# A change to a kernel

A Trainium2 kernel in Tile. Each change is traced through the code before it is run; then its result is given, and at the end why.

## The inputs

From the reference program:

~~~python
D_MODEL = 1024
BATCH = 1
SEQ = 2048
DEPTH = 1
D_MIX = D_MODEL
ATTN_WIDTH = D_MIX // 2
SSM_WIDTH = D_MIX - ATTN_WIDTH
QK_NOPE_DIM = 128
QK_ROPE_DIM = 64
V_HEAD_DIM = 128
N_ATTN_HEADS = ATTN_WIDTH // V_HEAD_DIM
Q_RANK = D_MODEL // 4
KV_RANK = D_MODEL // 8
ROPE_THETA = 10000.0
Q_BLOCK = 128
SSM_GROUP_CH = 16
SSM_GROUPS = SSM_WIDTH // SSM_GROUP_CH
SSM_STATE = 64
DT_MIN = 1e-3
DT_MAX = 1e-1
EPS = 1e-6
SPLITS = (Q_RANK, KV_RANK, QK_ROPE_DIM, ATTN_WIDTH, SSM_WIDTH, SSM_WIDTH)
D_IN = sum(SPLITS)
kernel_name = "hymba_mla_s5_sandwich_encoder"
_drawn_inputs = setup_inputs
def setup_inputs(seed: int = 0) -> dict:
    key = jax.random.key(seed)
    ks = jax.random.split(key, 24)
    f32 = jnp.float32
    L, G, P, H = DEPTH, SSM_GROUPS, SSM_STATE, SSM_GROUP_CH
    def nrm(k, shape, std):
        return jax.random.normal(k, shape, f32) * std
    def gain(k, n):
        return 1.0 + 0.05 * jax.random.normal(k, (L, n), f32)
    x = jax.random.normal(ks[0], (BATCH, SEQ, D_MODEL), f32)
    inc = jax.random.randint(ks[1], (BATCH, SEQ), 1, 3, dtype=jnp.int32)
    positions = jnp.cumsum(inc, axis=1, dtype=jnp.int32) - 1
    n_idx = jnp.arange(P, dtype=f32)
    lam_re = -0.5 + 0.01 * jax.random.normal(ks[2], (L, 2, G, P), f32)
    lam_im = math.pi * n_idx + 0.01 * jax.random.normal(ks[3], (L, 2, G, P), f32)
    log_dt = jax.random.uniform(ks[4], (L, 2, G), f32, math.log(DT_MIN), math.log(DT_MAX))
    return {
        "x": x,
        "positions": positions,
        "pre_norm_g": gain(ks[5], D_MODEL),
        "w_in": nrm(ks[6], (L, D_MODEL, D_IN), D_MODEL ** -0.5),
        "q_norm_g": gain(ks[7], Q_RANK),
        "w_uq": nrm(ks[8], (L, Q_RANK, N_ATTN_HEADS * (QK_NOPE_DIM + QK_ROPE_DIM)), Q_RANK ** -0.5),
        "kv_norm_g": gain(ks[9], KV_RANK),
        "w_ukv": nrm(ks[10], (L, KV_RANK, N_ATTN_HEADS * (QK_NOPE_DIM + V_HEAD_DIM)), KV_RANK ** -0.5),
        "attn_out_g": gain(ks[11], ATTN_WIDTH),
        "s5_lam_re": lam_re,
        "s5_lam_im": lam_im,
        "s5_log_dt": log_dt,
        "s5_b_re": nrm(ks[12], (L, 2, G, P, H), (2.0 * H) ** -0.5),
        "s5_b_im": nrm(ks[13], (L, 2, G, P, H), (2.0 * H) ** -0.5),
        "s5_c_re": nrm(ks[14], (L, 2, G, H, P), (2.0 * P) ** -0.5),
        "s5_c_im": nrm(ks[15], (L, 2, G, H, P), (2.0 * P) ** -0.5),
        "s5_d": nrm(ks[16], (L, SSM_WIDTH), 1.0),
        "w_glu": nrm(ks[17], (L, SSM_WIDTH, SSM_WIDTH), SSM_WIDTH ** -0.5),
        "b_glu": nrm(ks[18], (L, SSM_WIDTH), 0.02),
        "ssm_out_g": gain(ks[19], SSM_WIDTH),
        "w_out": nrm(ks[20], (L, D_MIX, D_MODEL), D_MIX ** -0.5),
        "post_norm_g": gain(ks[21], D_MODEL),
    }
def setup_inputs(seed=0):
    import zlib
    import numpy as np
    out = dict(_drawn_inputs(seed))
    spreads = {}
    factors = {'s5_lam_re': 200.0,
     'b_glu': 8.0,
     'ssm_out_g': 9.221,
     'q_norm_g': 4.24,
     'attn_out_g': 4.163,
     's5_log_dt': 22.216,
     's5_b_re': 29.328,
     's5_b_im': 29.008,
     's5_c_re': 29.104,
     's5_c_im': 29.056,
     's5_lam_im': 8.0}
    for name, (base, spread) in spreads.items():
        noise = np.random.default_rng([zlib.crc32(name.encode()), seed]).standard_normal(out[name].shape)
        drawn = base * np.exp(spread * noise) if base else spread * noise
        out[name] = __import__('jax').numpy.asarray(drawn.astype(out[name].dtype))
    for name, factor in factors.items():
        out[name] = (out[name] * factor).astype(out[name].dtype)
    return out
~~~

## The kernel

This version passes the check below. Parts that the changes do not touch are left out, as marked.

~~~python
import math
from contextlib import ExitStack
import numpy as np
import concourse.bass as bass
import concourse.tile as tile
from concourse import mybir
from concourse.masks import make_identity
from concourse._compat import with_exitstack
F32 = mybir.dt.float32
F32R = mybir.dt.float32r
BF16 = mybir.dt.bfloat16
I32 = mybir.dt.int32
AF = mybir.ActivationFunctionType
ALU = mybir.AluOpType
AX = mybir.AxisListType
PSUM = bass.MemoryType.PSUM
DRAM = bass.MemoryType.DRAM
P = 128
SEQ = 2048
DM = 1024
KD = DM // P
NT = SEQ // P
NH = 4
QR = 256
ROPE = 64
HALF = ROPE // 2
NZ = 448
NG = 32
GH = 16
T = 8
NC = SEQ // T
EPS = 1e-6
SCALE = (128 + 64) ** -0.5
MAGIC = 1.5 * 2.0 ** 23
TWO_PI = 2.0 * math.pi
# ... lines 36 to 41 left out
GELU_C = math.sqrt(2.0 / math.pi)
GELU_A = 0.044715
BUDGET = 1800
MANUAL = {mybir.EngineType.PE, mybir.EngineType.Activation, mybir.EngineType.DVE, mybir.EngineType.Pool, mybir.EngineType.SP}
def f32(a):
    return a.bitcast(F32)
class Metered:
    def __init__(self, eng):
        self.eng, self.n = eng, 0
    def __getattr__(self, name):
        f = getattr(self.eng, name)
        def call(out, *a, **k):
            self.n += 60 + math.prod(out.shape[1:])
            return f(out, *a, **k)
        return call
class Scratch:
    def __init__(self, pool, shape, tag):
        self.pool, self.shape, self.tag = pool, list(shape), tag
    def __call__(self):
        n = math.prod(self.shape[1:])
        t = self.pool.tile([P, 32 if n <= 32 else 512], F32, tag=self.tag, name=self.tag)[:, :n]
        return t.rearrange("p (a b) -> p a b", b=self.shape[2]) if len(self.shape) == 3 else t
def reduce_angle(eng, sc, out, ang):
    k = sc()
    eng.tensor_scalar(k, ang, 1.0 / TWO_PI, MAGIC, ALU.mult, ALU.add)
    eng.tensor_scalar(k, k, MAGIC, None, ALU.subtract)
    yield
    eng.scalar_tensor_tensor(out, k, -PI_1, ang, ALU.mult, ALU.add)
    for c in (PI_2, PI_3, PI_4):
        yield
        eng.scalar_tensor_tensor(out, k, -c, out, ALU.mult, ALU.add)
    yield
# ... lines 74 to 82 left out
    s2 = sc()
# ... lines 84 to 95 left out
def exp_of(eng, sc, pool, out, x):
# ... lines 97 to 108 left out
    e = pool.tile(sc.shape, I32, tag="expi", name="expi")
# ... lines 110 to 113 left out
def bc(ap, dims):
    return ap.to_broadcast(dims)
@with_exitstack
def tile_hymba(ctx, tc, x, pos, inv_freq, pre_g, w_in, q_g, w_uqT, w_uqr, kv_g, w_ukT, w_uv, attn_g,
# ... lines 118 to 121 left out
    V, A, G, PE, SP = nc.vector, nc.scalar, nc.gpsimd, nc.tensor, nc.sync
    xv = x.rearrange("(c s) d -> s c d", s=NT)
    ov = out.rearrange("(c s) d -> s c d", s=NT)
    dram = ctx.enter_context(tc.tile_pool(name="dram", bufs=1, space=DRAM))
    con = ctx.enter_context(tc.tile_pool(name="con", bufs=1))
    sm = ctx.enter_context(tc.tile_pool(name="sm", bufs=4))
    u_d = dram.tile([8, NG // 4, 2, 4 * GH, P], F32, tag="u_d", name="u_d")
    g_d = dram.tile([NT, P, 8, P], F32, tag="g_d", name="g_d")
    z_d = dram.tile([NT, P, NZ], F32, tag="z_d", name="z_d")
    o_d = dram.tile([NT, P, NH, P], F32, tag="o_d", name="o_d")
    y_d = dram.tile([8, NG // 4, 2, 4 * GH, P], F32, tag="y_d", name="y_d")
    k_d = dram.tile([NG, GH, 2 * T + 1, GH], F32, tag="k_d", name="k_d")
    ident = con.tile([P, P], F32, tag="ident", name="ident")
    make_identity(nc, ident)
    nhalf = con.tile([P, 4], F32, tag="nhalf", name="nhalf")
    G.memset(nhalf, -0.5)
    kvg = con.tile([P, 1], F32, tag="kvg", name="kvg")
    kvgs = con.tile([P, 1], F32, tag="kvgs", name="kvgs")
    qg = con.tile([P, 2], F32, tag="qg", name="qg")
    qgs = con.tile([P, 2], F32, tag="qgs", name="qgs")
    preg = con.tile([P, KD], F32, tag="preg", name="preg")
    def small_consts():
        SP.dma_start(kvg, kv_g)
        V.tensor_scalar(kvgs, kvg, SCALE, None, ALU.mult)
        SP.dma_start(qg, q_g)
        V.tensor_scalar(qgs, qg, SCALE, None, ALU.mult)
    def rsqrt_of(ss, n, scale, eps=EPS):
        v = sm.tile([P, n], F32, tag=f"rv{n}", name="rv")
        r = sm.tile([P, n], F32, tag=f"rr{n}", name="rr")
        V.tensor_scalar(v, ss, scale, eps, ALU.mult, ALU.add)
        G.tensor_tensor(r, v, nhalf[:, :n], ALU.pow)
        return r
    def split(hi, lo, src, scale=None):
        if scale is None:
            A.activation(hi, src, AF.Copy)
            V.tensor_tensor(lo, src, f32(hi), ALU.subtract)
        else:
            A.activation(hi, src, AF.Copy, scale=scale)
            V.scalar_tensor_tensor(lo, src, scale, f32(hi), ALU.mult, ALU.subtract)
    def mm3(ps, ahi, alo, bhi, blo, first, last):
        PE.matmul(ps, ahi, bhi, start=first, stop=False)
        PE.matmul(ps, ahi, blo, start=False, stop=False)
        PE.matmul(ps, alo, bhi, start=False, stop=last)
    midp = ctx.enter_context(tc.tile_pool(name="mid", bufs=1, side="right"))
    ropec = midp.tile([P, NT, HALF], F32, tag="ropec", name="ropec")
    ropes = midp.tile([P, NT, 2, HALF], F32, tag="ropes", name="ropes")
    F, n_tab = {}, 0
    for nm, m in ([("qr", T), ("qi", T)] + [(f"bt{i}", GH) for i in range(3)] + [("br", GH), ("bi", GH)]
                  + [(f"ct{i}", GH) for i in range(3)] + [(f"aa{i}", 16) for i in range(4)]
                  + [("bc", 16), ("bs", 16), ("rt", 1)]):
        F[nm] = 4 * n_tab, m
        n_tab += m
    tab_d = dram.tile([P, NG // 4, 4 * n_tab], F32, tag="tab_d", name="tab_d")
    ph1, ph1a, ph1b, ph1g = (ExitStack() for _ in range(4))
    def pool(st, name, bufs, **kw):
        return st.enter_context(tc.tile_pool(name=name, bufs=bufs, reuse_waits="tile", **kw))
    wp = {"z": pool(ph1a, "wpa", 1)}
    wp["u"] = wp["z"]
    stg = pool(ph1, "stg", 8, side="right")
    jp = pool(ph1, "jp", 1, side="right")
    hp = pool(ph1, "hp", 1, side="right")
    hh = hp.tile([P, KD, 2, P], F32R, tag="hh", name="hh")
    hl = hp.tile([P, KD, 2, P], F32R, tag="hl", name="hl")
    wp["gs"] = pool(ph1, "wpc", 1, side="right")
    wp["ga"] = pool(ph1g, "wpb", 1, side="right")
    s5t = pool(ph1g, "s5t", 7, side="right")
    xp = pool(ph1b, "xp", 2, side="right")
    s5p = pool(ph1b, "s5p", 1, side="right")
    psT = pool(ph1, "psT", 2, space=PSUM)
    psZ = pool(ph1, "psZ", 5, space=PSUM)
    psK = pool(ph1, "psK", 1, space=PSUM)
    BLK = [("z", 0, NZ), ("u", 960, 512), ("ga", 448, 512), ("gs", 1472, 512)]
    wh, wl = {}, {}
    def load_raw(nm, c0, n, k):
        ring, tag = (stg, "st") if k % 4 == 3 else (s5t, "sc")
        raw = ring.tile([P, 512], F32, tag=tag, name=f"raw_{nm}{k}")
        SP.dma_start(raw[:, :n], w_in[k * P:(k + 1) * P, c0:c0 + n])
        return raw
    def split_w(nm, n, k, raw):
        if nm not in wh:
            wh[nm] = wp[nm].tile([P, KD, n], F32R, tag=f"wh_{nm}", name=f"wh_{nm}")
            wl[nm] = wp[nm].tile([P, KD, n], F32R, tag=f"wl_{nm}", name=f"wl_{nm}")
        split(wh[nm][:, k, :], wl[nm][:, k, :], raw[:, :n], preg[:, k:k + 1])
    def load_w(nm, c0, n, ks=range(KD)):
        for k in ks:
            split_w(nm, n, k, load_raw(nm, c0, n, k))
    def load_x(s):
        xt = xp.tile([P, DM], F32, tag="xt", name=f"xt{s}")
        SP.dma_start(xt, xv[s])
        return xt
    def norm_x(xt):
        junk = jp.tile([P, DM], BF16, tag="junk", name="junk")
        ss = sm.tile([P, 1], F32, tag="ss", name="ss")
        A.activation(junk, xt, AF.Square, accum_out=ss)
        r = rsqrt_of(ss, 1, 1.0 / DM)
        V.tensor_scalar(xt, xt, r, None, ALU.mult)
    def turn(xt, t):
        pts = []
        for j in range(2):
            pt = psT.tile([P, 4, P], F32, tag="pt", name="pt")
            for k in range(4):
                PE.transpose(pt[:, k, :], xt[:, (4 * j + k) * P:(4 * j + k + 1) * P], ident)
            pts.append(pt)
        for j in range(2):
            split(hh[:, 4 * j:4 * j + 4, t, :], hl[:, 4 * j:4 * j + 4, t, :], pts[j])
    def gemm(nm, n, t, between=None):
        ps = psZ.tile([P, 512], F32, tag="z", name=f"z_{nm}")
        for k in range(KD):
            if k == 5 and between:
                between()
            mm3(ps[:, :n], hh[:, k, t, :], hl[:, k, t, :], wh[nm][:, k, :], wl[nm][:, k, :], k == 0, k == KD - 1)
        return ps
    def do_z(s, between=None):
        ps = gemm("z", NZ, s % 2, between)
        z = stg.tile([P, 512], F32, tag="st", name="zst")
        A.activation(z[:, :NZ], ps[:, :NZ], AF.Copy)
        junk = jp.tile([P, DM], BF16, tag="junk", name="junk")
        ss = sm.tile([P, 2], F32, tag="ss2", name="ss2")
        A.activation(junk[:, :256], z[:, 0:256], AF.Square, accum_out=ss[:, 0:1])
        A.activation(junk[:, 256:384], z[:, 256:384], AF.Square, accum_out=ss[:, 1:2])
        v = sm.tile([P, 2], F32, tag="rv2", name="rv")
        r = sm.tile([P, 2], F32, tag="rr2", name="rr")
        V.tensor_scalar(v[:, 0:1], ss[:, 0:1], 1.0 / 256, EPS, ALU.mult, ALU.add)
        V.tensor_scalar(v[:, 1:2], ss[:, 1:2], 1.0 / 128, EPS, ALU.mult, ALU.add)
        G.tensor_tensor(r, v, nhalf[:, 0:2], ALU.pow)
        G.tensor_scalar(z[:, 0:256], z[:, 0:256], r[:, 0:1], None, ALU.mult)
        G.tensor_scalar(z[:, 256:384], z[:, 256:384], r[:, 1:2], None, ALU.mult)
        G.dma_start(z_d[s], z[:, :NZ])
    def gemm_t(nm, half):
        ps = psZ.tile([P, 2, 2, P], F32, tag="z", name=f"z_{nm}")
        for j in range(2):
            w = slice((2 * half + j) * P, (2 * half + j + 1) * P)
            for k in range(KD):
                mm3(ps[:, j].rearrange("p t c -> p (t c)"), wh[nm][:, k, w], wl[nm][:, k, w],
                    hh[:, k].rearrange("p t c -> p (t c)"), hl[:, k].rearrange("p t c -> p (t c)"), k == 0, k == KD - 1)
        return ps
    def do_u(s, half):
        ps = gemm_t("u", half)
        st = stg.tile([P, 2, 2, P], F32, tag="st", name="ust")
        A.activation(st, ps, AF.Copy)
        a, s8 = divmod(s, 8)
        for q in range(4):
            A.dma_start(u_d[s8:s8 + 2, 4 * half + q, a].rearrange("t p c -> p t c"),
                         st[(q % 2) * 64:(q % 2) * 64 + 64, q // 2])
    def do_gate(s, nm, half, k):
        ps = gemm_t(nm, half)
        t = stg.tile([P, 2, 2, P], F32, tag="tt", name="tt", bufs=2)
        A.activation(t, ps, AF.Tanh, scale=0.5)
        st = stg.tile([P, 2, 2, P], F32, tag="st", name="gst")
        V.scalar_tensor_tensor(st, t, 1.0, ps, ALU.add, ALU.mult)
        for j in range(2):
            SP.dma_start(g_d[s + j, :, k:k + 2, :], st[:, :, j, :])
    VM = Metered(V)
    def rope_tables():
        pi = s5p.tile([P, NT], I32, tag="pi", name="pi")
        pf = s5p.tile([P, NT], F32, tag="pf", name="pf")
        SP.dma_start(pi, pos)
        V.tensor_copy(pf, pi)
        inv = s5p.tile([P, HALF], F32, tag="inv", name="inv")
# ... lines 281 to 288 left out
    def s5_params():
        e = VM
        sc = Scratch(s5t, [P, NG], "scs")
        def new(tag, m=1):
            return s5p.tile([P, NG] + ([m] if m > 1 else []), F32, tag=tag, name=tag)
        def store(nm, ap):
            o, m = F[nm]
            G.dma_start(tab_d[:, :, o:o + 4 * m], ap.rearrange("p (q g) m -> p q (g m)", g=4))
        def neg(src, m):
            t_ = Scratch(s5t, [P, NG, m], "sc")()
            e.tensor_scalar(t_, src, -1.0, None, ALU.mult)
            return t_
# ... lines 301 to 363 left out
        for nm, w in (("qr", wr), ("qi", wi)):
# ... lines 365 to 376 left out
        idx = {nm: s5p.tile([P, 16], F32, tag="idx" + nm, name="idx") for nm in "ab"}
        for nm, pat in (("b", [[1, 16]]), ("a", [[0, 2], [1, 8]])):
# ... lines 379 to 382 left out
        for nm, src in (("b", ph2), ("a", ph32)):
# ... lines 384 to 450 left out
        pc = psK.tile([P, 4, P], F32, tag="k", name="pc")
        rawn = neg(rawi, GH)
        yield from wait_steps(1)
        for n in range(4):
            w = slice(8 * n, 8 * n + 8)
            for j, (l_, r_) in enumerate(((br, rawr), (bi, rawn))):
                PE.matmul(pc[:, n, :], l_[:, w, :].rearrange("p g h -> p (g h)"),
                          r_[:, w, :].rearrange("p g h -> p (g h)"), start=j == 0, stop=j == 1)
        dsk = s5p.tile([P, 4], F32, tag="dsk", name="dsk")
# ... lines 460 to 474 left out
    def tables():
        yield from rope_tables()
        yield from s5_params()
    gen = tables()
    def wait_steps(n):
        for _ in range(n):
            VM.n += BUDGET
            yield
    def step():
        VM.n -= BUDGET
        while VM.n < 0 and next(gen, "end") != "end":
            pass
    def blocks(s):
        pair = [(do_u, (s, 0)), (do_u, (s, 1)), (do_gate, (s, "ga", 0, 0)), (do_gate, (s, "ga", 1, 2)),
                (do_gate, (s, "gs", 0, 4)), (do_gate, (s, "gs", 1, 6))]
        x1 = xs[1]
        z0, z1 = [(do_z, (s, (lambda: turn(x1, 1)) if s <= 2 else None))], [(do_z, (s + 1,))]
        for f, a in z0 + z1 + pair if s in (0, NT - 2) else z0 + pair + z1:
            f(*a)
            yield
    def absorbed():
        uq = [s5t.tile([P, 512], F32, tag="sc", name=f"uqT{j}") for j in range(2)]
        ukT = s5t.tile([P, 512], F32, tag="sc", name="ukT")
# ... lines 498 to 502 left out
        for k in range(2):
            pw = psZ.tile([P, 512], F32, tag="z", name="pw")
# ... lines 505 to 509 left out
        raw = stg.tile([P, 2, 256], F32, tag="st", name="rawq")
# ... lines 511 to 516 left out
    xt = xp.tile([P, DM], F32, tag="xt", name="xt0")
    halves = [slice(0, 512), slice(512, DM)]
    for c in halves:
        SP.dma_start(xt[:, c], xv[0][:, c])
    SP.dma_start(preg, pre_g)
    raws = [load_raw(*BLK[0], k) for k in range(4)]
    xs = [xt, load_x(1)]
    ss = sm.tile([P, 2], F32, tag="ss2", name="ss")
    junk = jp.tile([P, DM], BF16, tag="junk", name="junk")
    for j, c in enumerate(halves):
        A.activation(junk[:, c], xt[:, c], AF.Square, accum_out=ss[:, j:j + 1])
    v, r = (sm.tile([P, 1], F32, tag=f"r{x_}1", name=f"r{x_}") for x_ in "vr")
    V.scalar_tensor_tensor(v, ss[:, 0:1], EPS * DM, ss[:, 1:2], ALU.add, ALU.add)
    G.tensor_tensor(r, v, nhalf[:, :1], ALU.pow)
    for c in halves:
        V.tensor_scalar(xt[:, c], xt[:, c], r, math.sqrt(DM), ALU.mult, ALU.mult)
    for k in range(2):
        split_w("z", NZ, k, raws[k])
    turn(xt, 0)
    for k in range(2, 4):
        split_w("z", NZ, k, raws[k])
# ... lines 538 to 563 left out
    ph2, ph2s, ph2q, s5x = (ExitStack() for _ in range(4))
    vp = pool(ph2, "vp", 1)
    kn_h = vp.tile([P, NT, P], F32R, tag="kn_h", name="kn_h")
    kn_l = vp.tile([P, NT, P], F32R, tag="kn_l", name="kn_l")
    wuv = vp.tile([P, 512], F32, tag="wuv", name="wuv")
# ... lines 569 to 572 left out
    kT_h = kp.tile([P, SEQ], F32R, tag="kT_h", name="kT_h")
    kT_l = kp.tile([P, SEQ], F32R, tag="kT_l", name="kT_l")
    krS = kp.tile([P, SEQ], F32R, tag="krS", name="krS")
    def keys(q):
        t4 = slice(4 * q, 4 * q + 4)
        c = slice(q * 512, q * 512 + 512)
        zk = stg.tile([P, 4, P], F32, tag="st", name="zk")
        zr = stg.tile([P, 4, 2, HALF], F32, tag="st", name="zr")
# ... lines 581 to 583 left out
        kr2 = stg.tile([P, 4, 2, ROPE], F32, tag="st", name="kr2")
        kab = stg.tile([P, 2, 4, 2, HALF], F32, tag="tt", name="kab", bufs=2)
# ... lines 586 to 592 left out
        pt = psT.tile([P, 512], F32, tag="pt", name="ptk")
        for i in range(4):
            PE.transpose(pt[:, i * P:(i + 1) * P], zk[:, i, :], ident)
        split(kT_h[:, c], kT_l[:, c], pt)
        V.tensor_tensor(kn_l[:, t4, :], zk, f32(kn_h[:, t4, :]), ALU.subtract)
        yield
        pr = psZ.tile([P, 512], F32, tag="z", name="ptr")
        for i in range(4):
            PE.transpose(pr[:, i * P:(i + 1) * P], kr2[:, i].rearrange("p a b -> p (a b)"), ident)
        A.activation(krS[:, c], pr, AF.Copy)
        V.tensor_tensor(krS[64:P, c], pr[64:P, :], f32(krS[64:P, c]), ALU.subtract)
        yield
    zqs = {}
    def load_zq(b):
        zqs[b] = qt_p.tile([P, 2, QR], F32, tag="zq", name="zq")
        SP.dma_start(zqs[b], z_d[2 * b:2 * b + 2, :, 0:QR].rearrange("s c d -> c s d"))
    def qprep(b, ps_pool, tg):
        qo = [None] * NH
        if b == 0:
            load_zq(0)
            yield
        zq = zqs.pop(b)
        pt = ps_pool.tile([P, 512], F32, tag=tg, name="ptq")
# ... lines 616 to 620 left out
        zh = qt_p.tile([P, 2, 256], F32R, tag="zh", name="zh")
        zl = qt_p.tile([P, 2, 256], F32R, tag="zl", name="zl")
# ... lines 623 to 627 left out
        qd = []
        def nope(h):
            qo[h] = qp.tile([P, 4, 256], F32R, tag="qo", name=f"qo{b}_{h}")
            ps = ps_pool.tile([P, 512], F32, tag=tg, name="psq")[:, 0:256]
            w = slice(h * P, (h + 1) * P)
            for k in range(2):
                mm3(ps, wab_h[:, k, w], wab_l[:, k, w], zh[:, k, :], zl[:, k, :], k == 0, k == 1)
            A.activation(qo[h][:, 0, :], ps, AF.Copy, scale=kvgs)
            yield
            V.scalar_tensor_tensor(qo[h][:, 1, :], ps, kvgs, f32(qo[h][:, 0, :]), ALU.mult, ALU.subtract)
            yield
        def rope(t):
            s = 2 * b + t
            ps = ps_pool.tile([P, 512], F32, tag=tg, name="psr")
            w = slice(t * P, (t + 1) * P)
            for k in range(2):
                mm3(ps[:, 0:256], zh[:, k, w], zl[:, k, w], wqr_h[:, k, :], wqr_l[:, k, :], k == 0, k == 1)
            yield
            pv = ps[:, 0:256].rearrange("p (h a b) -> p h a b", h=NH, a=2)
            d = [P, NH, 2, HALF]
            ta = qt_p.tile(d, F32, tag="ta", name="ta")
            tb = qt_p.tile(d, F32, tag="tb", name="tb")
            V.tensor_tensor(ta, pv, bc(ropec[:, s, :].unsqueeze(1).unsqueeze(1), d), ALU.mult)
            V.tensor_tensor(tb, pv[:, :, ::-1, :], bc(ropes[:, s, :, :].unsqueeze(1), d), ALU.mult)
            q2 = qt_p.tile([P, NH, 2, ROPE], F32, tag="qd", name="qd", bufs=2)
            d2 = [P, NH, 2, ROPE]
            G.tensor_tensor(q2, bc(ta.rearrange("p h a b -> p h (a b)").unsqueeze(2), d2),
                            bc(tb.rearrange("p h a b -> p h (a b)").unsqueeze(2), d2), ALU.add)
            qd.append(q2)
            yield
        def rope_turn(t):
            pt = ps_pool.tile([P, NH, P], F32, tag=tg, name="ptr2")
            for h in range(NH):
                PE.transpose(pt[:, h, :], qd[t][:, h].rearrange("p a b -> p (a b)"), ident)
            w = slice(t * P, (t + 1) * P)
            for h in range(NH):
                A.activation(qo[h][:, 2, w], pt[:, h, :], AF.Copy)
            yield
            for h in range(NH):
                V.tensor_tensor(qo[h][:, 3, w], pt[:, h, :], f32(qo[h][:, 2, w]), ALU.subtract)
            yield
        for p_ in (rope(0), rope(1), nope(0), nope(1), nope(2), nope(3), rope_turn(0), rope_turn(1)):
            yield from p_
        return qo
    def both(*gens):
        out, live = [None] * len(gens), list(range(len(gens)))
        while live:
            for i in list(live):
                try:
                    next(gens[i])
                except StopIteration as e:
                    out[i] = e.value
                    live.remove(i)
        return out
    def run(g, n):
        for _ in range(n):
            next(g)
    SP.dma_start(wuv, w_uv)
    ab = absorbed()
    ks = [keys(q) for q in range(4)]
    run(ab, 1)
    run(ks[0], 1)
    next(blk)
    run(ks[0], 1)
    run(ks[1], 1)
    next(blk)
    run(ab, 1)
    run(ks[0], 2)
    run(ks[1], 1)
    run(ks[2], 1)
    ph1g.close()
    qp = pool(ph2s, "qp", 6)
    qt_p = pool(ph2q, "qt", 1)
    wab_h = qt_p.tile([P, 2, 512], F32R, tag="wab_h", name="wab_h")
    wab_l = qt_p.tile([P, 2, 512], F32R, tag="wab_l", name="wab_l")
    wqr_h = qt_p.tile([P, 2, 256], F32R, tag="wqr_h", name="wqr_h")
    wqr_l = qt_p.tile([P, 2, 256], F32R, tag="wqr_l", name="wqr_l")
    run(ab, 1)
    q0 = qprep(0, psZ, "z")
    next(q0)
    run(ks[2], 1)
# ... lines 709 to 728 left out
    def q0run():
        qo0.append((yield from q0))
# ... lines 731 to 733 left out
    s2 = pool(s5x, "s2", 1, side="right")
# ... lines 735 to 740 left out
    Gt = [s1.tile([P, 2 * NC + 2], F32, tag=f"G{i}", name=f"G{i}") for i in range(2)]
    Xm = [s1.tile([P, 2, NC], F32, tag=f"X{i}", name=f"X{i}") for i in range(2)]
    Bm = [s1.tile([P, 4, 2, 32], F32, tag=f"Bm{i}", name=f"Bm{i}") for i in range(2)]
# ... lines 744 to 746 left out
    def s5_load(q):
        tb = s1.tile([P, 4 * n_tab], F32, tag="tab", name=f"tab{q}", bufs=2)
        SP.dma_start(tb, tab_d[:, q, :])
        def fld(nm, n=1):
            o, m = F[nm]
            ap = tb[:, o:o + 4 * m * n]
            return ap.rearrange("p (r g m) -> p g r m", r=n, g=4) if n > 1 else ap.rearrange("p (g m) -> p g m", g=4)
        f = dict(qr=fld("qr"), qi=fld("qi"), bt=fld("bt0", 3), bb=fld("br", 2), ct=fld("ct0", 3), aa=fld("aa0", 4),
                 bc=fld("bc"), bs=fld("bs"), rt=fld("rt"), v=[])
        S5[q] = f
    def u_load(q):
        f = S5[q]
        f["u"] = s1.tile([P, 2, 4, P], F32, tag="u4", name=f"u4_{q}")
        for s8 in range(8):
            SP.dma_start(f["u"][s8 * GH:(s8 + 1) * GH].rearrange("h a g c -> h (a g) c"),
                         u_d[s8, q].rearrange("a (g h) c -> h (a g) c", g=4))
    U = [s1.tile([P, 2, 4, P], F32R, tag=f"u{x_}", name=f"u{x_}") for x_ in "hl"]
    M = [s1.tile([P, 4, P], F32R, tag=f"m{x_}", name=f"m{x_}") for x_ in "hl"]
    def u_split(q, half):
        w = slice(2 * half, 2 * half + 2)
        h, l_, r = (t_[:, :, w, :] for t_ in (*U, S5[q]["u"]))
        A.activation(h, r, AF.Copy)
        yield
        G.tensor_tensor(l_, r, f32(h), ALU.subtract)
    def m_split(q):
        m3 = S5[q].pop("m3")
        A.activation(M[0], m3, AF.Copy)
        yield
        G.tensor_tensor(M[1], m3, f32(M[0]), ALU.subtract)
    def ops4(tile_, q_r, q_i, c1, c2):
        d = [P, 2, T, GH]
        def q4(q):
            return bc(q.unsqueeze(1).unsqueeze(3), d)
        def c4(c):
            return bc(c.unsqueeze(2), d)
        return tile_.rearrange("p a (s h) -> p a s h", h=GH), q4(q_r), c4(c1), q4(q_i), c4(c2)
    def two(eng, tile_, tmp, *o):
        t4, q1, c1, q2, c2 = ops4(tile_, *o)
        eng.tensor_tensor(t4, q1, c1, ALU.mult)
        eng.tensor_tensor(ops4(tmp, *o)[0], q2, c2, ALU.mult)
    def v_build(q, i):
        f = S5[q]
        vt = s2.tile([P, 2, P], F32, tag="v", name="v", bufs=6)
        tmp = s2.tile([P, 2, P], F32, tag="tmp", name="tmp", bufs=2)
        two(G if q else V, vt, tmp, f["qr"][:, i, :], f["qi"][:, i, :], f["ct"][:, i, 0:2, :], f["ct"][:, i, 1:3, :])
        f["v"].append(vt)
        yield
        (G if q else V).tensor_tensor(vt, vt, tmp, ALU.add)
    def b_build(q):
        for p_, c in ((slice(0, 64), slice(0, GH)), (slice(64, P), slice(GH, 32))):
            G.tensor_copy(Bm[q % 2][p_, :, :, c], S5[q]["bb"][p_])
        yield
    def k_build(q):
        f = S5[q]
        bm = Bm[q % 2]
        pk = psM.tile([P, 512], F32, tag="m", name="pk")
# ... lines 803 to 806 left out
        ks = s2.tile([P, P], F32, tag="ks", name="ks")
# ... lines 808 to 813 left out
        m3 = s1.tile([P, 4, P], F32, tag="m3", name="m3")
# ... lines 815 to 817 left out
        f["m3"] = m3
    def in_time(t):
        return t.rearrange("p r (c a) -> p r a c", a=2)
    def of_tiles(t):
        return t.rearrange("p r (a c) -> p r a c", a=2)
    def group(g):
# ... lines 824 to 826 left out
        wt = s2.tile([P, 2, P], F32, tag="w", name="w")
        tmp = s2.tile([P, 2, P], F32, tag="tmp", name="tmp", bufs=2)
# ... lines 829 to 834 left out
        t3 = s2.tile([P, 3, 16, 16], F32, tag="t3", name="t3", bufs=2)
        t3b = s2.tile([P, 3, 16, 16], F32, tag="t3b", name="t3b")
        d = [P, 3, 16, 16]
        def b4(t):
            return bc(t[:, i, :].unsqueeze(1).unsqueeze(1), d)
# ... lines 840 to 846 left out
        pw = psM.tile([P, 512], F32, tag="m", name="pw2")
        for ri in range(2):
            PE.transpose(pw[:, ri * P:(ri + 1) * P], wt[:, ri, :], ident)
        wh_, wl_ = (s2.tile([P, 256], F32R, tag=x_, name=x_) for x_ in ("wTh", "wTl"))
# ... lines 851 to 855 left out
        px = psM.tile([P, 2, NC], F32, tag="m", name="px")
        for ri in range(2):
            w = slice(ri * P, (ri + 1) * P)
            mm3(px[:, ri, :], wh_[:, w], wl_[:, w], uh, ul, True, True)
        yield "post"
        d = [P, 2, NC]
        co, si = bc(t3[:, 1:2, :], d), t3[:, ::-2, :]
        ta = s2.tile(d, F32, tag="ta", name="ta")
        tb = s2.tile(d, F32, tag="tb", name="tb")
        V.tensor_tensor(ta, px, co, ALU.mult)
        V.tensor_tensor(tb, px[:, ::-1, :], si, ALU.mult)
        yield "pre"
        yield "post"
        xm, gt = Xm[g % 2], Gt[g % 2]
        V.tensor_tensor(in_time(xm), of_tiles(ta), of_tiles(tb), ALU.add)
        yield "pre"
        yield "post"
        df = bc(f["rt"][:, i, :], [P, NC - 1])
        for r in range(2):
            o = r * NC
            V.tensor_tensor_scan(gt[0:64, o + 2:o + NC + 1], df[0:64], xm[0:64, r, 0:NC - 1], 0.0, ALU.mult, ALU.add)
            V.tensor_tensor_scan(gt[64:P, o + 1:o + NC][:, ::-1], df[64:P], xm[64:P, r, 1:][:, ::-1], 0.0,
                                 ALU.mult, ALU.add)
        yield "pre"
        yield "post"
        g3 = gt[:, 1:2 * NC + 1].rearrange("p (a c) -> p a c", a=2)
        hc = s2.tile(d, F32, tag="hc", name="hc")
        tb2 = s2.tile(d, F32, tag="tb2", name="tb2")
        g4, co, si = in_time(g3), of_tiles(co), of_tiles(si)
        V.tensor_tensor(of_tiles(hc), g4, co, ALU.mult)
        G.tensor_tensor(of_tiles(tb2), g4[:, ::-1], si, ALU.mult)
        yield "pre"
        yield "post"
        V.tensor_tensor(hc, hc, tb2, ALU.subtract)
        yield "pre"
        yield "post"
# ... lines 892 to 894 left out
        py = psY.tile([P, 2, P], F32, tag="y", name="py")
# ... lines 896 to 902 left out
        if i == 0:
            f["y"] = s1.tile([P, 2, 4, P], F32, tag="y4", name=f"y4_{q}")
# ... lines 905 to 911 left out
    START = [S5_0]
    for g_ in range(NG):
        START.append(START[-1] + (6 if g_ in (20, 21) else 7))
    PLACE = {t_: (g_, t_ - START[g_]) for g_ in range(NG) for t_ in range(START[g_], START[g_ + 1])}
    V_AT = [0, 1, 3, 4]
    live, extra = [], []
# ... lines 918 to 950 left out
        for x_ in list(extra):
            if next(x_, "end") == "end":
                extra.remove(x_)
        for x_ in live:
            next(x_)
    def s5_post(t):
        for x_ in list(live):
            if next(x_) == "end":
                live.remove(x_)
    def scores(qo, st, k):
        c = slice(k * 512, (k + 1) * 512)
        st["s"] = []
        for qt in range(2):
            w = slice(qt * P, (qt + 1) * P)
            ps = psS.tile([P, 512], F32, tag="s", name="sc")
            PE.matmul(ps, qo[:, 0, w], kT_h[:, c], start=True, stop=False)
            PE.matmul(ps, qo[:, 0, w], kT_l[:, c], start=False, stop=False)
            PE.matmul(ps, qo[:, 1, w], kT_h[:, c], start=False, stop=False)
            PE.matmul(ps, qo[:, 2, w], krS[:, c], start=False, stop=False)
            PE.matmul(ps, qo[:, 3, w], krS[:, c], start=False, stop=True)
            V.tensor_reduce(st["nm"][:, qt, k:k + 1], ps, AX.X, ALU.max, negate=True)
            st["s"].append(ps)
    def expo(st, i):
        qt, kb = i % 2, i // 2
        e = ep.tile([P, 512], F32, tag="e", name="e")
        A.activation(e, st["s"][qt], AF.Exp, bias=st["nm"][:, qt, kb:kb + 1], accum_out=st["L"][:, qt, kb:kb + 1])
        st["e"][qt, kb] = e
    def stats(st):
        nm, L = st["nm"], st["L"]
        d = [P, 2, 4]
        m = sm.tile([P, 2], F32, tag="m", name="m")
        V.tensor_reduce(m, nm, AX.X, ALU.min)
        f = sm.tile(d, F32, tag="f", name="f")
# ... lines 984 to 988 left out
        t = sm.tile([P, 2], F32, tag="lt", name="lt")
# ... lines 990 to 993 left out
    def norm(st, i, eng):
        qt, kb = i % 2, i // 2
        e, f = st["e"][qt, kb], st["f"][:, qt, kb:kb + 1]
        if eng == "V":
            V.tensor_scalar(e, e, f, None, ALU.mult)
        elif eng == "G":
            G.tensor_tensor(e, e, bc(f, [P, 512]), ALU.mult)
        else:
            A.activation(e, e, AF.Copy, scale=f)
    def transp(st, j, tail=None):
        pt = (psX if tail and j % 3 == 2 else psP).tile([P, 2, 2, P], F32, tag="p", name="pt2")
# ... lines 1005 to 1009 left out
        if tail is None:
            hi = pp.tile([P, 512], F32R, tag="phi", name="phi")
            lo = pp.tile([P, 512], F32R, tag="plo", name="plo")
        else:
            hi = pp.tile([P, 512], F32R, tag="phi" if j % 2 else "plo", name="phi")
            lo = ep.tile([P, 512], F32R, tag="e", name="plo")
        st["p"][j] = hi, lo
        return pt.rearrange("p a b c -> p (a b c)"), hi, lo
    def av(st, j):
        if j == 0:
            st["av"] = psA.tile([P, 256], F32, tag="av", name="av")
        hi, lo = st["p"].pop(j)
        for kk in range(2):
            kt = 2 * j + kk
            w = slice(kk * 256, (kk + 1) * 256)
            o = st["av"]
            PE.matmul(o, kn_h[:, kt, :], hi[:, w], start=kt == 0, stop=False)
            PE.matmul(o, kn_l[:, kt, :], hi[:, w], start=False, stop=False)
            PE.matmul(o, kn_h[:, kt, :], lo[:, w], start=False, stop=kt == NT - 1)
        if j == 7:
            st["avs"] = op.tile([P, 256], F32, tag="avs", name="avs")
            A.activation(st["avs"], st["av"], AF.Copy)
    def unit_out(b, h, st):
        ps = psQ.tile([P, 512], F32, tag="q", name="po")[:, 0:256]
        PE.matmul(ps, wuv[:, h * P:(h + 1) * P], st["avs"], start=True, stop=True)
        o = op.tile([P, 2, P], F32, tag="o", name="o")
        A.activation(o.rearrange("p t c -> p (t c)"), ps, AF.Copy)
        SP.dma_start(o_d[2 * b:2 * b + 2, :, h, :].rearrange("t p c -> p t c"), o)
    wo_h, wo_l, W3 = {}, {}, {}
    ph3w = ExitStack()
    def out_weights():
# ... lines 1041 to 1043 left out
        def load_w3(n):
            raws.append(rawp.tile([P, DM], F32, tag="raw", name="raw"))
            if n < 2:
                SP.dma_start(raws[n].rearrange("p (k c) -> p k c", k=2),
                             w_glu[2 * n * P:2 * (n + 1) * P, :].rearrange("(k p) c -> p k c", p=P))
            elif n < KD + 2:
                SP.dma_start(raws[n], w_out[(n - 2) * P:(n - 1) * P, :])
        load_w3(0)
        load_w3(1)
        ga = wp3.tile([P, KD], F32, tag="ga", name="ga")
        SP.dma_start(ga[:, 0:4], attn_g)
        SP.dma_start(ga[:, 4:8], ssm_g)
        halfc = wp3.tile([P, 1], F32, tag="halfc", name="halfc")
        G.memset(halfc, 0.5)
        hb = wp3.tile([P, 4], F32, tag="hb", name="hb")
        SP.dma_start(hb, b_glu)
        ones = wp3.tile([P, 1], F32, tag="ones", name="ones")
        G.memset(ones, 1.0)
        wg_h = wp3.tile([P, 4, 512], F32R, tag="wg_h", name="wg_h")
        wg_l = wp3.tile([P, 4, 512], F32R, tag="wg_l", name="wg_l")
        W3.update(hb=hb, ones=ones, wg_h=wg_h, wg_l=wg_l)
        for k in range(KD):
            wo_h[k] = wp3.tile([P, DM], F32R, tag=f"woh{k}", name=f"woh{k}")
            wo_l[k] = wp3.tile([P, DM], F32R, tag=f"wol{k}", name=f"wol{k}")
# ... lines 1068 to 1086 left out
    def mixer():
# ... lines 1088 to 1093 left out
        def half(ap, h):
            return ap[:, 2 * h:2 * h + 2].rearrange("p a t c -> p (a t c)")
        def load_y(m):
            a, s8 = divmod(2 * m, 8)
            y = yp.tile([P, 4, 2, P], F32, tag="y", name="y")
            for t in range(2):
                for q in range(2):
                    SP.dma_start(y[64 * q:64 * q + 64, :, t, :], y_d[s8 + t, q::2, a].rearrange("q r c -> r q c"))
            return dict(m=m, y=y, pg=[], acc=[], res={})
        def load_og(d):
            pl, m = og[d["m"] % 2], d["m"]
            d["o"] = pl.tile([P, 4, 2, P], F32, tag="o", name="o")
            d["g"] = pl.tile([P, 8, 2, P], F32, tag="g", name="g")
            for t in range(2):
                SP.dma_start(d["o"][:, :, t, :], o_d[2 * m + t])
                SP.dma_start(d["g"][:, :, t, :], g_d[2 * m + t])
        def gelu(d):
            ys = [half(d["y"], h) for h in range(2)]
            ts = [tp.tile([P, 512], F32, tag="t", name="t") for h in range(2)]
            def cubic(h):
                A.activation(ts[h], ys[h], AF.Square)
                V.scalar_tensor_tensor(ts[h], ts[h], 1.0 / GELU_A, ys[h], ALU.add, ALU.mult)
            def gate(h):
                V.scalar_tensor_tensor(ys[h], ts[h], 1.0, ys[h], ALU.add, ALU.mult)
# ... lines 1118 to 1125 left out
            for nm in ("yh", "yl"):
                d[nm] = tp.tile([P, 4, 2, P], F32R, tag=nm, name=nm, bufs=2 if nm == "yh" else 1)
# ... lines 1128 to 1136 left out
        def glu(d, ob):
            j = ob % 2
            if j == 0:
                d["pg"].append(ps3.tile([P, 2, 2 * P], F32, tag="pg", name="pg"))
            w = slice(ob * P, (ob + 1) * P)
            for k in range(4):
                mm3(d["pg"][-1][:, j, :], wg_h[:, k, w], wg_l[:, k, w], d["yh"][:, k].rearrange("p t c -> p (t c)"),
                    d["yl"][:, k].rearrange("p t c -> p (t c)"), k == 0, k == 3)
        def part(d, src, h, c):
            if "ah" not in d:
                for nm in ("ah", "al"):
                    d[nm] = lp["a", d["m"] % 2].tile([P, 8, 2, P], F32R, tag=nm, name=nm)
            return *(half(d[nm][:, c:c + 4], h) for nm in ("ah", "al")), half(src, h)
        def hi(p_):
            A.activation(p_[0], p_[2], AF.Copy)
        def lo(p_):
            V.tensor_tensor(p_[1], p_[2], f32(p_[0]), ALU.subtract)
        def squares(d, src, h, scale):
            q = tp.tile([P, 2, 2 * P], F32, tag="sq", name="sq")
            A.activation(q.rearrange("p a c -> p (a c)"), half(src, h), AF.Square, scale=scale)
            return q
        def summed(d, sq):
            acc = tp.tile([P, 2 * P], F32, tag="acc", name="acc")
            G.tensor_tensor(sq[0], sq[0], sq[1], ALU.add)
            G.tensor_tensor(acc, sq[0][:, 0, :], sq[0][:, 1, :], ALU.add)
            d["acc"].append(acc)
# ... lines 1163 to 1178 left out
        def ssm(d):
            ys, gs = ([half(d["y"], h) for h in range(2)], [half(d["g"], 2 + h) for h in range(2)])
            vs = [tp.tile([P, 2, 2 * P], F32, tag="v", name="v") for h in range(2)]
            def tanh(h):
                for j in range(2):
                    A.activation(vs[h][:, j, :], d["pg"][h][:, j, :], AF.Tanh, scale=0.5,
                                 bias=hb[:, 2 * h + j:2 * h + j + 1])
            def gate(h):
                V.scalar_tensor_tensor(ys[h], vs[h].rearrange("p a c -> p (a c)"), 1.0, ys[h], ALU.add, ALU.mult)
                V.tensor_tensor(gs[h], ys[h], gs[h], ALU.mult)
# ... lines 1189 to 1205 left out
        def factors(d):
            ss = ps3.tile([P, 4], F32, tag="ss", name="ss", bufs=1)
            for t in range(2):
                for br in range(2):
                    o = 2 * t + br
                    PE.matmul(ss[:, o:o + 1], d["acc"][br][:, t * P:(t + 1) * P], ones, start=True, stop=True)
            d["r"] = rsqrt_of(ss, 4, 1.0 / 512)
        PARTS, LAST = [(0, 512), (512, DM)], [(0, 512), (512, 768), (768, DM)]
        def wout_mm(d, t, cs):
            c = slice(*cs)
            d["po"] = []
            for br in range(2):
                po = lp["ps"].tile([P, 512], F32, tag="o", name="po")[:, 0:c.stop - c.start]
                for k in range(4 * br, 4 * br + 4):
                    mm3(po, d["ah"][:, k, t, :], d["al"][:, k, t, :], wo_h[k][:, c], wo_l[k][:, c], k % 4 == 0, k % 4 == 3)
                d["po"].append(po)
        def comb(d, t, cs):
            if cs[0] == 0:
                d["res"][t] = (lp["res"].tile([P, DM], F32, tag="res", name="res"),
                               sm.tile([P, 4], F32, tag="ss2", name="ss2"), [])
            res, s2_, sums = d["res"][t]
            c, w = slice(*cs), slice(0, cs[1] - cs[0])
            u = lp["u"].tile([P, 512], F32, tag="u", name="u")[:, w]
# ... lines 1229 to 1231 left out
            jk = lp["u"].tile([P, 512], BF16, tag="jk", name="jk", bufs=1)[:, w]
# ... lines 1233 to 1238 left out
        def post(d, t):
            res, _, sums = d["res"].pop(t)
            s = 2 * d["m"] + t
            r = sm.tile([P, 1], F32, tag="rr1", name="rr")
# ... lines 1243 to 1252 left out
        def load_x3(d, t):
            d["x", t] = lp["xr"].tile([P, DM], F32, tag="xr", name="xr")
            SP.dma_start(d["x", t], xv[2 * d["m"] + t])
        def stage(g):
            if g is not None:
                next(g, None)
        NP = NT // 2
# ... lines 1260 to 1287 left out
        for nm, bufs in (("u", 2), ("res", 2), ("xr", 3)):
            lp[nm] = pool(ctx, nm, bufs)
        postg = pool(ctx, "pg", 1).tile([P, DM], F32, tag="postg", name="postg")
# ... lines 1291 to 1351 left out
    NU = len(units)
    qo = {0: qo0[0]}
    sts = {}
    NLAG, LAG, AVLAG = 4, 5, 6
    QOFF = {0, 1, 2, 4, 5, 6}
    s5_pre(-1)
    p3 = None
    TAIL = "VAVAGGGG"
# ... lines 1360 to 1387 left out
    for p in range(4 * NU + AVLAG + 1):
# ... lines 1389 to 1401 left out
        if not tail:
            b, h = units[n]
            if k == 0:
                sts[n] = dict(e={}, p={}, nm=sm.tile([P, 2, 4], F32, tag="nm", name="nm"),
                              L=sm.tile([P, 2, 4], F32, tag="L", name="L"))
# ... lines 1407 to 1447 left out
_OUTS = [((SEQ, DM), "float32")]
# ... lines 1449 to 1480 left out
def build(nc, arrays):
    args = [nc.dram_tensor(f"in_{k}_dram", a.shape, mybir.dt.from_np(a.dtype), kind="ExternalInput").ap()
            for k, a in arrays.items()]
    outs = [nc.dram_tensor(f"out_{i}_dram", shape, mybir.dt.from_np(np.dtype(dtype)), kind="ExternalOutput").ap()
            for i, (shape, dtype) in enumerate(_OUTS)]
    with tile.TileContext(nc) as tc:
        tile_hymba(tc, *args, *outs)
def kernel(**inputs):
    import concourse.bacc as _bacc
    from concourse.bass_utils import run_bass_kernel_spmd as _run
    arrays = layout({k: np.asarray(v) for k, v in inputs.items()})
    nc = _bacc.Bacc("TRN2", target_bir_lowering=False, num_devices=1)
    build(nc, arrays)
    r = _run(nc, [{f"in_{k}_dram": a for k, a in arrays.items()}], core_ids=[0])
    return r.results[0]["out_0_dram"].reshape(1, SEQ, DM)
~~~

## The check

Each version is built for the chip and then run in the instruction-level simulator with its race detector on. The run must end, and the outputs must be finite and agree with the reference within bounds. A version can fail by a data race, a semaphore race, a deadlock, NaN or inf, wrong values, a read of memory that it has not written, or a refusal by the build. The simulator fills memory that was never written with NaN and refuses most reads of bytes that still belong to an earlier tile. Tile gives a tile its slot at its first write; tiles of one tag take their slots in the order in which the code first writes them, while other ready work may be reordered; a deadlock over slots is found when the kernel is built.

## Change 1, to the kernel above

~~~diff
--- before.py
+++ after.py
@@ -178,7 +178,6 @@
     wp = {"z": pool(ph1a, "wpa", 1)}
     wp["u"] = wp["z"]
     stg = pool(ph1, "stg", 8, side="right")
-    jp = pool(ph1, "jp", 1, side="right")
     hp = pool(ph1, "hp", 1, side="right")
     hh = hp.tile([P, KD, 2, P], F32R, tag="hh", name="hh")
     hl = hp.tile([P, KD, 2, P], F32R, tag="hl", name="hl")
@@ -209,12 +208,20 @@
         xt = xp.tile([P, DM], F32, tag="xt", name=f"xt{s}")
         SP.dma_start(xt, xv[s])
         return xt
+    halves = [slice(0, 512), slice(512, DM)]
+    def sum_x(xt):
+        ss = sm.tile([P, 2], F32, tag="ss2", name="ss")
+        junk = psK.tile([P, 512], F32, tag="k", name="junk")
+        for j, c in enumerate(halves):
+            A.activation(junk, xt[:, c], AF.Square, accum_out=ss[:, j:j + 1])
+        return root_x(ss)
+    def root_x(ss):
+        v, r = (sm.tile([P, 1], F32, tag=f"r{x_}1", name=f"r{x_}") for x_ in "vr")
+        V.scalar_tensor_tensor(v, ss[:, 0:1], EPS * DM, ss[:, 1:2], ALU.add, ALU.add)
+        G.tensor_tensor(r, v, nhalf[:, :1], ALU.pow)
+        return r
     def norm_x(xt):
-        junk = jp.tile([P, DM], BF16, tag="junk", name="junk")
-        ss = sm.tile([P, 1], F32, tag="ss", name="ss")
-        A.activation(junk, xt, AF.Square, accum_out=ss)
-        r = rsqrt_of(ss, 1, 1.0 / DM)
-        V.tensor_scalar(xt, xt, r, None, ALU.mult)
+        V.tensor_scalar(xt, xt, sum_x(xt), math.sqrt(DM), ALU.mult, ALU.mult)
     def turn(xt, t):
         pts = []
         for j in range(2):
@@ -235,7 +242,7 @@
         ps = gemm("z", NZ, s % 2, between)
         z = stg.tile([P, 512], F32, tag="st", name="zst")
         A.activation(z[:, :NZ], ps[:, :NZ], AF.Copy)
-        junk = jp.tile([P, DM], BF16, tag="junk", name="junk")
+        junk = psK.tile([P, 512], F32, tag="k", name="junk")
         ss = sm.tile([P, 2], F32, tag="ss2", name="ss2")
         A.activation(junk[:, :256], z[:, 0:256], AF.Square, accum_out=ss[:, 0:1])
         A.activation(junk[:, 256:384], z[:, 256:384], AF.Square, accum_out=ss[:, 1:2])
@@ -448,7 +455,7 @@
         yield
         store("bt0", neg(x2, GH))
         yield from wait_steps(2)
-        pc = psK.tile([P, 4, P], F32, tag="k", name="pc")
+        pc = psZ.tile([P, 4, P], F32, tag="z", name="pc")
         rawn = neg(rawi, GH)
         yield from wait_steps(1)
         for n in range(4):
@@ -515,19 +522,12 @@
             split(wqr_h[:, k, :], wqr_l[:, k, :], raw[:, k, :], qgs[:, k:k + 1])
         yield
     xt = xp.tile([P, DM], F32, tag="xt", name="xt0")
-    halves = [slice(0, 512), slice(512, DM)]
     for c in halves:
         SP.dma_start(xt[:, c], xv[0][:, c])
     SP.dma_start(preg, pre_g)
     raws = [load_raw(*BLK[0], k) for k in range(4)]
     xs = [xt, load_x(1)]
-    ss = sm.tile([P, 2], F32, tag="ss2", name="ss")
-    junk = jp.tile([P, DM], BF16, tag="junk", name="junk")
-    for j, c in enumerate(halves):
-        A.activation(junk[:, c], xt[:, c], AF.Square, accum_out=ss[:, j:j + 1])
-    v, r = (sm.tile([P, 1], F32, tag=f"r{x_}1", name=f"r{x_}") for x_ in "vr")
-    V.scalar_tensor_tensor(v, ss[:, 0:1], EPS * DM, ss[:, 1:2], ALU.add, ALU.add)
-    G.tensor_tensor(r, v, nhalf[:, :1], ALU.pow)
+    r = sum_x(xt)
     for c in halves:
         V.tensor_scalar(xt[:, c], xt[:, c], r, math.sqrt(DM), ALU.mult, ALU.mult)
     for k in range(2):
@@ -599,8 +599,9 @@
         pr = psZ.tile([P, 512], F32, tag="z", name="ptr")
         for i in range(4):
             PE.transpose(pr[:, i * P:(i + 1) * P], kr2[:, i].rearrange("p a b -> p (a b)"), ident)
-        A.activation(krS[:, c], pr, AF.Copy)
-        V.tensor_tensor(krS[64:P, c], pr[64:P, :], f32(krS[64:P, c]), ALU.subtract)
+        A.activation(krD[64:P, c], pr[64:P, :], AF.Copy)
+        A.activation(krS[0:64, c], pr[0:64, :], AF.Copy)
+        V.tensor_tensor(krS[64:P, c], pr[64:P, :], f32(krD[64:P, c]), ALU.subtract)
         yield
     zqs = {}
     def load_zq(b):
@@ -649,7 +650,7 @@
             tb = qt_p.tile(d, F32, tag="tb", name="tb")
             V.tensor_tensor(ta, pv, bc(ropec[:, s, :].unsqueeze(1).unsqueeze(1), d), ALU.mult)
             V.tensor_tensor(tb, pv[:, :, ::-1, :], bc(ropes[:, s, :, :].unsqueeze(1), d), ALU.mult)
-            q2 = qt_p.tile([P, NH, 2, ROPE], F32, tag="qd", name="qd", bufs=2)
+            q2 = qt_p.tile([P, NH, 2, ROPE], F32, tag="qd", name="qd")
             d2 = [P, NH, 2, ROPE]
             G.tensor_tensor(q2, bc(ta.rearrange("p h a b -> p h (a b)").unsqueeze(2), d2),
                             bc(tb.rearrange("p h a b -> p h (a b)").unsqueeze(2), d2), ALU.add)
@@ -666,7 +667,7 @@
             for h in range(NH):
                 V.tensor_tensor(qo[h][:, 3, w], pt[:, h, :], f32(qo[h][:, 2, w]), ALU.subtract)
             yield
-        for p_ in (rope(0), rope(1), nope(0), nope(1), nope(2), nope(3), rope_turn(0), rope_turn(1)):
+        for p_ in (nope(0), nope(1), rope(0), nope(2), nope(3), rope_turn(0), rope(1), rope_turn(1)):
             yield from p_
         return qo
     def both(*gens):
@@ -692,10 +693,12 @@
     run(ks[1], 1)
     next(blk)
     run(ab, 1)
-    run(ks[0], 2)
+    run(ks[0], 1)
     run(ks[1], 1)
     run(ks[2], 1)
     ph1g.close()
+    krD = pool(ph2s, "kd", 1).tile([P, SEQ], F32R, tag="krD", name="krD")
+    run(ks[0], 1)
     qp = pool(ph2s, "qp", 6)
     qt_p = pool(ph2q, "qt", 1)
     wab_h = qt_p.tile([P, 2, 512], F32R, tag="wab_h", name="wab_h")
@@ -860,14 +863,13 @@
         yield "post"
         d = [P, 2, NC]
         co, si = bc(t3[:, 1:2, :], d), t3[:, ::-2, :]
-        ta = s2.tile(d, F32, tag="ta", name="ta")
         tb = s2.tile(d, F32, tag="tb", name="tb")
-        V.tensor_tensor(ta, px, co, ALU.mult)
         V.tensor_tensor(tb, px[:, ::-1, :], si, ALU.mult)
+        V.tensor_tensor(px, px, co, ALU.mult)
         yield "pre"
         yield "post"
         xm, gt = Xm[g % 2], Gt[g % 2]
-        V.tensor_tensor(in_time(xm), of_tiles(ta), of_tiles(tb), ALU.add)
+        V.tensor_tensor(in_time(xm), of_tiles(px), of_tiles(tb), ALU.add)
         yield "pre"
         yield "post"
         df = bc(f["rt"][:, i, :], [P, NC - 1])
@@ -880,7 +882,7 @@
         yield "post"
         g3 = gt[:, 1:2 * NC + 1].rearrange("p (a c) -> p a c", a=2)
         hc = s2.tile(d, F32, tag="hc", name="hc")
-        tb2 = s2.tile(d, F32, tag="tb2", name="tb2")
+        tb2 = s2.tile(d, F32, tag="tb", name="tb2")
         g4, co, si = in_time(g3), of_tiles(co), of_tiles(si)
         V.tensor_tensor(of_tiles(hc), g4, co, ALU.mult)
         G.tensor_tensor(of_tiles(tb2), g4[:, ::-1], si, ALU.mult)
@@ -967,9 +969,12 @@
             PE.matmul(ps, qo[:, 0, w], kT_l[:, c], start=False, stop=False)
             PE.matmul(ps, qo[:, 1, w], kT_h[:, c], start=False, stop=False)
             PE.matmul(ps, qo[:, 2, w], krS[:, c], start=False, stop=False)
-            PE.matmul(ps, qo[:, 3, w], krS[:, c], start=False, stop=True)
-            V.tensor_reduce(st["nm"][:, qt, k:k + 1], ps, AX.X, ALU.max, negate=True)
             st["s"].append(ps)
+        for qt, kr in enumerate((krS, krD)):
+            r = slice(64 * qt, 64 * qt + 64)
+            PE.matmul(st["s"][qt], qo[r, 3, qt * P:(qt + 1) * P], kr[r, c], start=False, stop=True)
+        for qt in range(2):
+            V.tensor_reduce(st["nm"][:, qt, k:k + 1], st["s"][qt], AX.X, ALU.max, negate=True)
     def expo(st, i):
         qt, kb = i % 2, i // 2
         e = ep.tile([P, 512], F32, tag="e", name="e")
@@ -1027,7 +1032,7 @@
             PE.matmul(o, kn_l[:, kt, :], hi[:, w], start=False, stop=False)
             PE.matmul(o, kn_h[:, kt, :], lo[:, w], start=False, stop=kt == NT - 1)
         if j == 7:
-            st["avs"] = op.tile([P, 256], F32, tag="avs", name="avs")
+            st["avs"] = op.tile([P, 256], F32, tag="avs", name="avs", bufs=1)
             A.activation(st["avs"], st["av"], AF.Copy)
     def unit_out(b, h, st):
         ps = psQ.tile([P, 512], F32, tag="q", name="po")[:, 0:256]
~~~

### Trace

1. Hunks in diff order.
   - `jp` (2 KiB, right side) is removed.
   - `sum_x`/`root_x` are new. Their junk is `psK` tag `k`, [P,512] F32, which is one bank. `norm_x` now goes through them, with `sm` tags `ss2`, `rv1`, `rr1`.
   - `do_z` junk moves to `psK`.
   - `pc` moves from `psK` to `psZ` tag `z` (5 slots).
   - The inline start-up norm becomes `sum_x(xt)`.
   - `keys` writes `krD[64:P]`, then `krS[0:64]`, then `krS[64:P]`.
   - `qd` goes from 2 slots to 1, and the part order in `qprep` changes.
   - One `run(ks[0],1)` moves behind `ph1g.close()` and the new pool `kd`.
   - `group`: `ta` goes, the product is written into `px`, and `tb2` shares tag `tb`.
   - `scores`: the last rope matmul becomes two 64-row matmuls, and the reduces move later.
   - `avs` gets 1 slot.

2. Norm arithmetic. `root_x` gives (ss0 + EPS·1024 + ss1)^-0.5, and `V.tensor_scalar(xt, xt, sum_x(xt), math.sqrt(DM), ...)` multiplies by 32. The product is (ss/1024 + EPS)^-0.5, as before. Both accumulator columns `ss[:, 0:1]` and `ss[:, 1:2]` are written before being read. `halves` is now defined above its first use, and the later loops over it still find it in the same function. The values agree.

3. Is the PSUM junk legal? ScalarE writes F32 there. The Trainium skill allows 4-byte ScalarE writes to PSUM, and both halves write the same 512 columns from one engine. Nobody reads the data; only the accumulator in SBUF is used. `do_z` writes columns 0:256 and 256:384 of its own tile. With `pc` gone, no printed tile but junk uses tag `k`, so each slot waits only on an earlier ScalarE pair. No printed line still names `jp`.

4. Can `pc` in `psZ` jam the ring? It is one [P,4,P] F32 tile of 2048 bytes, the size of a `z` slot. It is written by eight matmuls in four closed groups, each with `start=j == 0`, one after another, so clearing the bits of finished groups loses nothing. Its readers are left out, but they are table work after it. Four slots remain for gemms, each freed by its own evacuation, and `gemm` needs one at a time. No printed line makes a reader of `pc` need all four others.

5. Is `krD` bound when `keys` first uses it? The step naming it ends at the generator's last yield. `run` uses bare `next(g)`, and the old code made 1+1+2 = 4 such calls on `ks[0]`, so `keys` has at least 4 yields and the third call cannot reach the last. New calls on `ks[0]` before the pool number 3; `ks[1]` has 2 and `ks[2]` has 1. The fourth call on `ks[0]` comes after `krD = pool(ph2s, "kd", 1)...`. The closure name exists in time.

6. Are the bytes right? `kr2` is [P,4,2,ROPE] and its transpose gives 128 rows. The old residue line subtracted from row half 64:128 its own rounded copy, and the q side builds two copies, so both halves carry the same rope key. New `krD[64:P]` is the rounded high part, `krS[0:64]` the high part, and `krS[64:P] = pr - krD` the low part. The vector instruction has one PSUM input and one SBUF input, both starting at partition 64. `krD[0:64]` is never written; is it read? `kr[r, c]` reads `krD` with r = 64:128 at qt=1, and the residue line in `keys` reads `krD[64:P, c]`. It is not.

7. `scores` by hand, k=0. qt=0 issues four matmuls into bank A, then four into bank B. Then `qo[0:64, 3, 0:128]` with `krS[0:64, 0:512]` goes to A with stop, and `qo[64:128, 3, 128:256]` with `krD[64:128, 0:512]` goes to B. Both contract q_lo with k_hi, since the two row halves of `qo[:,3]` are copies. The dropped q_lo·k_lo term is the one `mm3` also omits. For k=3 the columns are 1536:2048, inside SEQ.

8. Do the row tiles collide? The Trainium skill says different row tiles must not write one bank at once. The two half matmuls target separate live PSUM tiles, hence separate banks. Before the B half, the latest write to B was a full 128-row matmul that shares rows 64–127, so these are not disjoint row tiles; the A half likewise shares rows 0–63 with its predecessor. TensorE matmuls also start and complete in program order per the skill. Operand start partitions agree at 0 and 64. Both tiles were already live together until `expo`, so `psS` needs no more slots, and the reduces follow both stops.

9. `qprep` order: nope0, nope1, rope0, nope2, nope3, turn0, rope1, turn1. `rope_turn(0)` indexes `qo[0..3]`, all created by then, and `qd[0]`. With one `qd` slot, q2(1) is written after turn0's transposes read q2(0), so the reader precedes in code. The old order would have put q2(1) before turn0; the new one does not. Yields stay 2 per part, 16 in total, so callers' counts hold. nope2 comes two steps sooner and may wait for a `qo` slot held by an earlier head. That head's scores do not need the new `qo`, so the wait delays but forms no visible cycle. The loop placing these steps is left out.

10. `group`: `tb` reads `px[:, ::-1, :]` first, then `V.tensor_tensor(px, px, co, ...)` overwrites it elementwise with identical access, F32 into PSUM with one PSUM input. The next stage adds `of_tiles(px)` and `of_tiles(tb)`, again one PSUM input. `px` holds its `psM` slot one stage longer, and the added stage needs only vector work on existing tiles.

11. Shared tag `tb`, one slot, stages counted from `px`: tb written at 0, read at 1; tb2 written at 3, read at 4; the next group's tb is 7 later (6 in two cases). Every reader precedes the next first write in code, and GpSimd's `tb2` write touches SBUF only. This closes for first, middle and last groups.

12. `avs` with one slot: av j=7 of a unit, then `unit_out` reads it; the next is four positions on. The dispatch is left out. The matmul reading the old `avs` does not depend on the new one.

13. Space. `krD` adds 8 KiB; `jp`, `qd`, `ta`, `tb2` give back 2 KiB each and `avs` some more, not all in the same phase. `kd` opens after `ph1g` releases `wpb` and `s5t`. The pool list is partly left out, so the total cannot be formed.

14. Weighing. No printed line gives a fault. The riskiest new access is the 64-row matmul pair, closed by separate banks and by `r = slice(64 * qt, 64 * qt + 64)` selecting only written rows of `krD`. Residual risk lies in SBUF space and the hidden schedule. The forecast is a pass.

Verdict before the run: it passes the check (chance of passing: 80 in 100).

### Result

The version passed the check. It also gave the right result on a Trainium2 chip.

## Why change 1 passed

A near version deadlocked:

~~~text
DeadlockException: Deadlock detected!
Tile junk_3871 (needed by I-3873, InstActivation from kernel.py::239) is waiting for a slot of tag 'k' of pool 'psK' (bufs=1); all of that tag's slots are held by pc_3707.
If the tiles on a line above must be live at the same time, raise bufs= for their tag or give some of them another tag.
  line 1497, in kernel: build(nc, arrays)
  line 1490, in build: with tile.TileContext(nc) as tc:
~~~

From that version to this one (the hunks that bear on the fault; 3 others are left out):

~~~diff
--- before.py
+++ after.py
@@ -235,5 +243,5 @@
         z = stg.tile([P, 512], F32, tag="st", name="zst")
         A.activation(z[:, :NZ], ps[:, :NZ], AF.Copy)
-        junk = psK.tile([P, DM], BF16, tag="k", name="junk")
+        junk = psK.tile([P, 512], F32, tag="k", name="junk")
         ss = sm.tile([P, 2], F32, tag="ss2", name="ss2")
         A.activation(junk[:, :256], z[:, 0:256], AF.Square, accum_out=ss[:, 0:1])
@@ -448,5 +456,5 @@
         store("bt0", neg(x2, GH))
         yield from wait_steps(2)
-        pc = psK.tile([P, 4, P], F32, tag="k", name="pc")
+        pc = psZ.tile([P, 4, P], F32, tag="z", name="pc")
         rawn = neg(rawi, GH)
         yield from wait_steps(1)
~~~

The place most likely to break was the single `psK` slot (`bufs=1`, tag `k`). Of the printed tiles it formerly held only `pc`, while junk lived in the SBUF pool `jp`. Change 1 puts the junk tiles that lived in `jp` there, in `sum_x` and `do_z`. It holds because the same change moves the other tenant out: `pc = psZ.tile([P, 4, P], F32, tag="z", name="pc")`. Of the printed tiles, tag `k` then carries only junk, which nobody reads, so each junk waits only for the earlier pair of ScalarE writes. `pc` fills one of five `z` slots and leaves four for the gemms.

The near version kept `pc = psK.tile(..., tag="k")` beside junk in the one slot. Its message says so: `junk_3871`, needed by I-3873, waits for tag `k` while `pc_3707` holds it. That junk is `do_z`'s: counted from the hunk header, line 239 of the near version is `A.activation(junk[:, :256], z[:, 0:256], ...)`. `pc` is table work that `step()` spreads between the blocks, so blocks with their own junk can fall inside its life. What kept `pc` from being released is not printed: its readers are left out.

The deciding rule shows in the message: a tile of a tag waits until a slot is freed, and a wait that can never end stops the build. So nothing of the near version reached a chip. Its BF16 junk in PSUM was also changed, to F32; the Trainium skill wants 4-byte ScalarE writes there, and that point was not run.

The trace in hindsight. The forecast was right. Step 3 decided it: with `pc` gone from tag `k`, junk waits only on earlier junk. Step 4 then checked that `pc` leaves four `z` slots. Step 4 rested on the left-out readers of `pc`, step 12 on the left-out dispatch, and step 13 formed no space total. The passing build settles the fit in space and the slot orders of `z`, `qd`, `tb`, `avs` and `psM`; the correct result on a Trainium2 chip supports the in-place `px` write and the 64-row matmul pair. The trace did not spell out what sharing tag `k` would have caused; the near version shows it.

To carry over. When scratch tiles move into a one-slot PSUM tag, list every other tile of that tag and check that none stays live, across interleaved generator steps, while the scratch is needed.
